# A change to a kernel

A Trainium2 kernel in Tile for eight cores. Each change is traced through the code before it is run; then its result is given, and at the end why.

## The inputs

From the reference program:

~~~python
D_MODEL = 1024
BATCH = 1
SEQ = 256
DEPTH = 2
N_MIXERS = 4
D_FF = 2816
N_MOD = 9
EPS = 1e-6
Q_BLOCK = 128
GRID_W = 64
POOL_WINDOWS = (2, 4, 8, 16)
N_POOL = len(POOL_WINDOWS)
POOL_GROUP = D_MODEL // N_POOL
DIFF_HEADS = 8
DIFF_HEAD_DIM = D_MODEL // DIFF_HEADS // 2
DIFF_V_DIM = 2 * DIFF_HEAD_DIM
ROPE_THETA = 500000.0
ROT_DIM = DIFF_HEAD_DIM // 4
GQA_HEADS = 8
GQA_KV_HEADS = 2
GQA_HEAD_DIM = D_MODEL // GQA_HEADS
GQA_GROUP = GQA_HEADS // GQA_KV_HEADS
GQA_Q_DIM = GQA_HEADS * GQA_HEAD_DIM
GQA_KV_DIM = GQA_KV_HEADS * GQA_HEAD_DIM
AXIAL_THETA = 10000.0
AXIAL_DIM = GQA_HEAD_DIM // 2
CONV_WIDTH = 3
kernel_name = "hybrid_interleaved_adaln_encoder"
_drawn_inputs = setup_float32
def setup_float32(seed: int = 0) -> dict:
    key = jax.random.key(0)
    ks = jax.random.split(key, 24)
    def nrm(k, shape, scale):
        return jax.random.normal(k, shape, jnp.float32) * scale
    D = D_MODEL
    return {
        "x": nrm(ks[0], (BATCH, SEQ, D), 1.0),
        "c": nrm(ks[1], (BATCH, D), 1.0),
        "mod_w": nrm(ks[2], (DEPTH, D, N_MOD * D), 0.5 * D ** -0.5),
        "mod_b": nrm(ks[3], (DEPTH, N_MOD * D), 0.02),
        "norm_g": 1.0 + nrm(ks[4], (DEPTH, 3, D), 0.1),
        "ffn_w_gu": nrm(ks[5], (DEPTH, 2, D, 2 * D_FF), D ** -0.5),
        "ffn_w_down": nrm(ks[6], (DEPTH, 2, D_FF, D), D_FF ** -0.5),
        "pool_w": nrm(ks[7], (N_POOL, POOL_GROUP, POOL_GROUP), POOL_GROUP ** -0.5),
        "pool_scale": 1.0 + nrm(ks[8], (D,), 0.1),
        "diff_w_qkv": nrm(ks[9], (D, 3 * D), D ** -0.5),
        "diff_lambda": nrm(ks[10], (4, DIFF_HEAD_DIM), 0.1),
        "diff_subln_g": 1.0 + nrm(ks[11], (DIFF_V_DIM,), 0.1),
        "diff_w_o": nrm(ks[12], (D, D), D ** -0.5),
        "gqa_w_qkv": nrm(ks[13], (D, GQA_Q_DIM + 2 * GQA_KV_DIM), D ** -0.5),
        "gqa_q_norm_g": 1.0 + nrm(ks[14], (GQA_HEAD_DIM,), 0.1),
        "gqa_k_norm_g": 1.0 + nrm(ks[15], (GQA_HEAD_DIM,), 0.1),
        "gqa_w_o": nrm(ks[16], (D, D), D ** -0.5),
        "conv_w_in": nrm(ks[17], (D, 3 * D), D ** -0.5),
        "conv_w": nrm(ks[18], (CONV_WIDTH, D), CONV_WIDTH ** -0.5),
        "conv_w_out": nrm(ks[19], (D, D), D ** -0.5),
        "final_g": 1.0 + nrm(ks[20], (D,), 0.1),
    }
def setup_float32(seed=0):
    import zlib
    import numpy as np
    out = dict(_drawn_inputs(seed))
    spreads = {}
    factors = {'diff_lambda': 2.956, 'diff_subln_g': 2.836}
    for name, (base, spread) in spreads.items():
        noise = np.random.default_rng([zlib.crc32(name.encode()), seed]).standard_normal(out[name].shape)
        drawn = base * np.exp(spread * noise) if base else spread * noise
        out[name] = __import__('jax').numpy.asarray(drawn.astype(out[name].dtype))
    for name, factor in factors.items():
        out[name] = (out[name] * factor).astype(out[name].dtype)
    return out
def setup_inputs():
    return {k: jnp.asarray(v).astype(jnp.bfloat16) for k, v in setup_float32(0).items()}
~~~

## The kernel

This version passes the check below. Parts that the changes do not touch are left out, as marked.

~~~python
import math
import ml_dtypes
import numpy as np
import concourse.bass as bass
from concourse import mybir
F32 = mybir.dt.float32
BF = mybir.dt.bfloat16
I32 = mybir.dt.int32
ACTF = mybir.ActivationFunctionType
OP = mybir.AluOpType
AX = mybir.AxisListType
CORES = ("core_a", "core_b", "hbm")
EPS = 1e-6
# ... lines 14 to 20 left out
        "diff_w_o": (CORES, None),
    }
def _tables():
    ident = np.eye(128, dtype=np.float32)
    rot = np.zeros((128, 128), np.float32)
    for b in (0, 64):
        for d in range(8):
# ... lines 28 to 34 stand in the diff
    sn = np.zeros((128, 256), np.float32)
    for b in (0, 64):
        for h in (0, 8):
            cs[b + h:b + h + 8] = np.cos(ang)
            sn[b + h:b + h + 8] = np.sin(ang)
    rope = np.concatenate([cs, sn], axis=1)
    pool = np.zeros((8, 2, 96), np.float32)
    for r in range(8):
        for s in range(2):
            t = 128 * s + 16 * r + np.arange(16)
            for g, w in enumerate((2, 4, 8, 16)):
                cnt = np.clip(t + w // 2, 0, 256) - np.clip(t - w // 2, 0, 256)
                pool[r, s, g * 16:(g + 1) * 16] = 1.0 / cnt
            tw = 128 * s + 16 * r - 8 + np.arange(32)
            pool[r, s, 64:96] = (tw >= 0) & (tw < 256)
# ... lines 50 to 55 stand in the diff
    cb_np, rope_np, pool_np = _tables()
    cb_d = nc.inline_tensor(cb_np, name="cb_tab")
    rope_d = nc.inline_tensor(rope_np, name="rope_tab")
    pool_d = nc.inline_tensor(pool_np, name="pool_tab")
    pid_s = nc.sync.partition_id()
    pid_v = nc.vector.partition_id()
    with (
        tc.sbuf_pool(name="wt", bufs=1) as W,
        tc.sbuf_pool(name="wk", bufs=2) as K,
        tc.psum_pool(name="ps", bufs=3) as PS,
    ):
        def wt(shape, dt, name, tag=None):
            return W.tile(shape, dt, name=name, tag=tag or name)
        def ps_gu(shape=(128, 512), dt=F32):
            return PS.tile(list(shape), dt, name="gu", tag="gu", bufs=3)
        def ps_y(shape=(128, 512), dt=F32):
            return PS.tile(list(shape), dt, name="yp", tag="yp", bufs=3)
        def ps_r(shape=(128, 512), dt=F32):
            return PS.tile(list(shape), dt, name="rd", tag="rd", bufs=2)
        x_sb = wt([128, 2, 1024], BF, "x_sb", "wg11")
        xn = wt([128, 2, 1024], BF, "xn", "wu11")
        xTp = wt([128, 8, 272], BF, "xTp", "wd11")
# ... lines 78 to 84 stand in the diff
        subg = wt([128, 1], BF, "subg")
        MP = ((0, 16), (16, 32), (48, 24))
        modw = [[None] * 3, [None] * 3]
        wg = [[None, None], [None, None]]
        wu = [[None, None], [None, None]]
        wd = [[None, None], [None, None]]
        late = {}
        def q_mod(l, i):
            b, n = MP[i]
            modw[l][i] = t = wt([128, n * 128], BF, f"modw{l}{i}", f"modw{i}")
            h = n * 64 if n > 16 else n * 128
            for k in range(0, n * 128, h):
                yield h * 128 * 2 / 3.3e5, t[:, k:k + h], ins["mod_w"][l][:, b * 128 + k:b * 128 + k + h]
        def q_gu(l, j, which):
            src = ins["ffn_w_gu"][l][j].rearrange("(c p) f -> p c f", p=128)
            t = (wg, wu)[which]
            t[l][j] = wt([128, 8, FF], BF, f"w{which}{l}{j}", f"w{'gu'[which]}{l}{j}")
            for k in range(0, 8, 4):
                yield 1.1, t[l][j][:, k:k + 4, :], src[:, k:k + 4, bass.ds(pid_s * FF + 2816 * which, FF)]
        def q_d(l, j):
            src = ins["ffn_w_down"][l][j]
# ... lines 106 to 111 stand in the diff
        def q_qkv():
            qsrc = ins["diff_w_qkv"].rearrange("(c p) f -> p c f", p=128)
            late["wqkv"] = t = wt([128, 8, 3, 128], BF, "wqkv")
            for i in range(3):
                yield 1.46, t[:, :, i, :], qsrc[:, :, bass.ds(pid_s * 128 + 1024 * i, 128)]
        def q_att():
            late["rope"] = t = wt([128, 512], F32, "rope")
            yield 0.8, t[:], rope_d[:, :]
            late["wo"] = t = wt([128, 1024], BF, "wo")
            yield 0.8, t[:], ins["diff_w_o"][:, :]
        def stream(*gens):
            for key, g in gens:
                for item in g:
                    yield key, item
                done.add(key)
        done = set()
        def pull(gen, budget=1e9, until=None, gate=None):
            while budget > 0 and (until is None or until not in done):
                got = next(gen, None)
                if got is None:
                    break
                _, (cost, o, i) = got
                ld = nc.sync.dma_start(out=o, in_=i)
                budget -= cost
                if gate is not None:
# ... lines 137 to 163 stand in the diff
        rs_out = [[wt([128, 8, 8, rs_w[i]], BF, f"rs{i}{s}") for s in range(2)] for i in range(5)]
        ag_out = [[wt([128, 8, 8, 16], BF, f"ag{i}{s}") for s in range(2)] for i in range(4)]
        fin_out = [wt([128, 1024], BF, f"fo{s}") for s in range(2)]
        shared = [t[:] for t in fin_out] + [t[:] for a in rs_out + ag_out + m_out for t in a]
# ... lines 168 to 198 stand in the diff
                n = MP[i][1]
                p = ps_r()
# ... lines 201 to 208 stand in the diff
                v.tensor_reduce(out=mod[l][:, b0:b0 + n], in_=m_out[l][i][:].rearrange("p r b -> p b r"),
                                axis=AX.X, op=OP.add)
                src = pt[l][:, b0:b0 + n]
                v.tensor_tensor(out=mod[l][:, b0:b0 + n], in0=mod[l][:, b0:b0 + n], in1=src, op=OP.add)
                for f, k in ((make_A, 0),) if i == 0 else ((make_G, 0), (make_A, 1), (make_G, 1)) if i == 1 else ((make_A, 2), (make_G, 2)):
                    f(l, k)
            v.memset(xTp[:, :, 0:8], 0.0)
            v.memset(xTp[:, :, 264:272], 0.0)
            v.memset(h0[:, :, 0:8], 0.0)
# ... lines 218 to 242 stand in the diff
            def blk(l, j):
                return mod[l][:, 8 * j:8 * j + 8]
            A = [[wt([128, 8], F32, f"A{l}{n}") for n in range(3)] for l in range(2)]
            B = [[blk(l, 3 * n) for n in range(3)] for l in range(2)]
            Gt = [[wt([128, 8], F32, f"G{l}{n}") for n in range(3)] for l in range(2)]
            def make_A(l, n):
                v.scalar_tensor_tensor(out=A[l][n][:], in0=blk(l, 3 * n + 1), scalar=1.0, in1=gT[l][n],
                                       op0=OP.add, op1=OP.mult)
            def make_G(l, n):
                g = blk(l, 3 * n + 2)
                if n == 1 and l == 0:
                    v.tensor_tensor(out=Gt[l][n][:], in0=g, in1=pscale, op=OP.mult)
                else:
                    v.tensor_scalar(out=Gt[l][n][:], in0=g, scalar1=0.5 if n != 1 else 1.0, scalar2=None, op0=OP.mult)
            mod_done(0, 0)
            def affine(eng, out, in_, a, b):
                if eng is sc:
# ... lines 260 to 278 stand in the diff
                    p = ps_gu()
                    ex = K.tile([128, n], F32, name="ex", tag="ex", bufs=3)
                    for k, w in enumerate((wg[l][j], wu[l][j])):
# ... lines 282 to 293 stand in the diff
                        for f in range(3):
                            m = 96 if f == 2 else 128
# ... lines 296 to 338 stand in the diff
                yield from norm_gather(xc[s][:], l, n, i, s)
            def final_chain(s):
                xc[s] = reduce_add(rs_out[4][s], xc[s][:], 16)
                h = K.tile([128, 8, 16], BF, name="hs", tag="hs", bufs=4)
                yield from norm(xc[s][:], 16, fing, None, h[:])
                p = ps_gu((16, 8, 128), BF)
                for c in range(8):
# ... lines 346 to 353 stand in the diff
                pw = late["pw"]
# ... lines 355 to 363 stand in the diff
                t16 = K.tile([128, 2, 16], F32, name="t16", tag="t16")
                v.tensor_tensor(out=t2[:, :, 1:32], in0=h[:, :, 0:31], in1=h[:, :, 1:32], op=OP.add)
                v.tensor_tensor(out=t4[:, :, 2:31], in0=t2[:, 2:8, 1:30], in1=t2[:, 2:8, 3:32], op=OP.add)
                v.tensor_tensor(out=t8[:, :, 4:29], in0=t4[:, 2:6, 2:27], in1=t4[:, 2:6, 6:31], op=OP.add)
                v.tensor_tensor(out=t16[:], in0=t8[:, 2:4, 4:20], in1=t8[:, 2:4, 12:28], op=OP.add)
                d = K.tile([128, 8, 16], F32, name="pd", tag="pd")
                parts = (t2[:, 0:2, 8:24], t4[:, 0:2, 8:24], t8[:, 0:2, 8:24], t16[:])
                for g in range(4):
                    v.tensor_tensor(out=d[:, 2 * g:2 * g + 2, :], in0=parts[g],
                                    in1=pinv[s][:, g, :].unsqueeze(1).to_broadcast([128, 2, 16]), op=OP.mult)
                db = K.tile([128, 8, 16], BF, name="pdb", tag="pdb")
                v.tensor_tensor(out=db[:], in0=d[:], in1=h[:, :, 8:24], op=OP.subtract)
                yield
                p = ps_r((128, 8, 16))
                for g in range(4):
                    for e in range(2):
                        for k in range(2):
                            pe.matmul(p[:, 2 * g + e, :], lhsT=pw[:, 2 * g + k, e * 128:(e + 1) * 128],
# ... lines 382 to 433 stand in the diff
            need("att")
            wqkv, rope, wo = late["wqkv"], late["rope"], late["wo"]
            lprod = K.tile([128, 2, 64], F32, name="lprod")
            lsum = K.tile([128, 2], F32, name="lsum")
            lexp = K.tile([128, 2], F32, name="lexp")
            nlam = wt([128, 1], F32, "nlam")
            lv = lamb[:].rearrange("p (a b d) -> p a b d", a=2, b=2)
            v.tensor_tensor(out=lprod[:], in0=lv[:, :, 0, :], in1=lv[:, :, 1, :], op=OP.mult)
            v.tensor_reduce(out=lsum[:], in_=lprod[:], axis=AX.X, op=OP.add)
            sc.activation(out=lexp[:], in_=lsum[:], func=ACTF.Exp)
            v.tensor_tensor(out=nlam[:], in0=lexp[:, 1:2], in1=lexp[:, 0:1], op=OP.subtract)
            v.tensor_scalar(out=nlam[:], in0=nlam[:], scalar1=-LAM_INIT, scalar2=None, op0=OP.add)
            qz = [wt([128, 2, 128], BF, f"qz{s}") for s in range(2)]
            kz = wt([128, 256], BF, "kz")
            vz = [wt([128, 128], BF, f"vz{s}") for s in range(2)]
            gsub = wt([128, 1], F32, "gsub")
            v.tensor_scalar(out=gsub[:], in0=subg[:], scalar1=1.0 - LAM_INIT, scalar2=None, op0=OP.mult)
            for s in range(2):
                v.memset(qz[s][:], 0.0)
            def qkv(s):
                hc = hcols(2, s)
                p = ps_gu()
                for i in range(2):
                    for c in range(8):
                        pe.matmul(p[:, i * 128:(i + 1) * 128], lhsT=wqkv[:, c, i, :], rhs=hc(c), start=c == 0, stop=c == 7)
# ... lines 459 to 464 stand in the diff
                vt = K.tile([128, 128], BF, name="vt", tag="vt")
                sc.activation(out=vt[:], in_=pv[:, 0:128], func=ACTF.Copy)
                pvt = ps_y((128, 128), BF)
                pe.transpose(pvt[:], vt[:], ident)
                v.tensor_copy(out=vz[s][:], in_=pvt[:])
                pr = ps_r((128, 2, 128))
                pe.matmul(pr[:], lhsT=rotT, rhs=qk[:], start=True, stop=True)
                cs = rope[:, s * 128:s * 128 + 128].unsqueeze(1).to_broadcast([128, 2, 128])
                sn = rope[:, 256 + s * 128:256 + s * 128 + 128].unsqueeze(1).to_broadcast([128, 2, 128])
                t1 = K.tile([128, 2, 128], F32, name="qt1", tag="hw")
                t2 = K.tile([128, 2, 128], F32, name="qt2", tag="t2")
                v.tensor_tensor(out=t1[:], in0=qk[:], in1=cs, op=OP.mult)
                v.tensor_tensor(out=t2[:], in0=pr[:], in1=sn, op=OP.mult)
                v.tensor_tensor(out=kz[:, s * 128:s * 128 + 128], in0=t1[:, 1, :], in1=t2[:, 1, :], op=OP.add)
                for h in range(2):
                    q = slice(64 * h, 64 * h + 64)
                    v.tensor_tensor(out=qz[s][q, h, :], in0=t1[q, 0, :], in1=t2[q, 0, :], op=OP.add)
            def attend(s):
                p = ps_gu((128, 2, 256))
# ... lines 484 to 490 stand in the diff
                    sc.activation(out=P[:, h, :], in_=p[:, h, :], func=ACTF.Exp, bias=nm[:, h:h + 1],
# ... lines 492 to 518 stand in the diff
                    for h in range(2):
# ... lines 520 to 542 stand in the diff
~~~

## The check

Each version is built for the chip and then run in the instruction-level simulator with its race detector on. The run must end, and the outputs must be finite and agree with the reference within bounds. A version can fail by a data race, a semaphore race, a deadlock, NaN or inf, wrong values, a read of memory that it has not written, or a refusal by the build. The simulator fills memory that was never written with NaN and refuses most reads of bytes that still belong to an earlier tile. Tile gives a tile its slot at its first write; tiles of one tag take their slots in the order in which the code first writes them, while other ready work may be reordered; a deadlock over slots is found when the kernel is built.

## Change 1, to the kernel above

~~~diff
--- before.py
+++ after.py
@@ -28,7 +28,13 @@
             rot[b + d, b + d + 8] = -1.0
             rot[b + d + 8, b + d] = 1.0
     cb = np.concatenate([ident, rot.T, np.full((128, 128), 1.0 / 1024, np.float32),
-                         np.full((128, 128), 1.0 / 128, np.float32)], axis=1)
+                         np.full((128, 128), 1.0 / 128, np.float32), np.zeros((128, 256), np.float32)], axis=1)
+    left = np.float32(EPS)
+    for k in range(3):
+        part = np.float32(ml_dtypes.bfloat16(left))
+        cb[k, 512:640] = part
+        left = np.float32(left - part)
+    cb[0:3, 640:768] = 1.0
     inv = 1.0 / (500000.0 ** (np.arange(0, 16, 2, dtype=np.float64) / 16))
     ang = np.arange(256)[None, :] * inv[:, None]
     cs = np.ones((128, 256), np.float32)
@@ -50,6 +56,10 @@
     pool = np.repeat(pool.reshape(8, 1, 192), 128, axis=1).reshape(1024, 192)
     return cb.astype(ml_dtypes.bfloat16), rope, np.ascontiguousarray(pool)
 def kernel(tc, ins, outs):
+    E = mybir.EngineType
+    with tc.manual_schedule(engines={E.PE, E.DVE, E.Activation, E.Pool, E.SP}):
+        _body(tc, ins, outs)
+def _body(tc, ins, outs):
     nc = tc.nc
     v, sc, pe, gp = nc.vector, nc.scalar, nc.tensor, nc.gpsimd
     G = [list(range(8))]
@@ -78,7 +88,7 @@
         h0 = wt([128, 8, 272], BF, "h0", "wqkv")
         c_sb = wt([128, 1], BF, "c_sb")
         lamb = wt([128, 256], BF, "lamb")
-        cb = wt([128, 512], BF, "cb")
+        cb = wt([128, 768], BF, "cb")
         tr1 = wt([128, 128], BF, "tr1")
         tr2 = wt([128, 128], BF, "tr2")
         poolt = wt([128, 192], F32, "poolt")
@@ -106,6 +116,10 @@
             t = wd[l][j] = wt([128, 3, 1024], BF, f"wd{l}{j}")
             yield 1.56, t[:, 0:2, :], src[0:256, :].rearrange("(a p) d -> p a d", p=128)
             yield 0.6, t[0:96, 2, :], src[256:352, :]
+        def q_small():
+            yield 0.3, poolt[:], pool_d[bass.ds(pid_s * 128, 128), :]
+            yield 0.2, lamb[:], ins["diff_lambda"].rearrange("a d -> (a d)").partition_broadcast(128)
+            yield 0.1, subg[:], ins["diff_subln_g"].rearrange("(p a) -> p a", a=1)
         def q_pool():
             late["pw"] = t = wt([128, 8, 256], BF, "pw")
             yield 1.6, t[:], ins["pool_w"].rearrange("g (k p) e -> p (g k) e", p=128)
@@ -137,27 +151,30 @@
                     tc.add_manual_dep(ld.ins, gate.ins.name,
                                       mybir.DependencyInfo(mybir.DependencyClass.Sync, mybir.DependencyReason.DATA),
                                       reason="the send goes first")
-        nc.sync.dma_start(out=c_sb[:], in_=ins["c"].rearrange("a p -> p a"))
-        for a in range(2):
-            nc.sync.dma_start(out=x_sb[:, a, :], in_=ins["x"][0][a * 128:(a + 1) * 128, :])
+        nc.sync.dma_start(out=x_sb[:, 0, :], in_=ins["x"][0][0:128, :])
+        sc.dma_start(out=c_sb[:], in_=ins["c"].rearrange("a p -> p a"))
+        nc.sync.dma_start(out=x_sb[:, 1, :], in_=ins["x"][0][128:256, :])
         sc.dma_start(out=cb[:], in_=cb_d[:, :])
+        first = stream((None, q_mod(0, 0)), (None, q_gu(0, 0, 0)))
+        pull(first)
         sc.dma_start(out=tr1[0:72, :], in_=ins["mod_b"][0].rearrange("(b p) -> b p", p=128))
         sc.dma_start(out=tr1[72:120, :], in_=ins["norm_g"].rearrange("l n (c p) -> (l n c) p", p=128))
-        first = stream((None, q_mod(0, 0)), (None, q_gu(0, 0, 0)))
-        pull(first)
+        sc.dma_start(out=tr2[0:72, :], in_=ins["mod_b"][1].rearrange("(b p) -> b p", p=128))
+        sc.dma_start(out=tr2[72:80, :], in_=ins["pool_scale"].rearrange("(c p) -> c p", p=128))
+        sc.dma_start(out=tr2[80:88, :], in_=ins["final_g"].rearrange("(c p) -> c p", p=128))
         rest = stream(("gu00", q_gu(0, 0, 1)), ("m01", q_mod(0, 1)), ("wd00", q_d(0, 0)), ("m02", q_mod(0, 2)),
+                      ("small", q_small()),
                       ("pw", q_pool()), ("gu01", q_gu(0, 1, 0)), ("gu01", q_gu(0, 1, 1)), ("wd01", q_d(0, 1)),
                       ("m10", q_mod(1, 0)), ("gu10", q_gu(1, 0, 0)), ("gu10", q_gu(1, 0, 1)), ("m11", q_mod(1, 1)),
                       ("wd10", q_d(1, 0)), ("m12", q_mod(1, 2)),
                       ("qkv", q_qkv()), ("att", q_att()), ("gu11", q_gu(1, 1, 0)), ("gu11", q_gu(1, 1, 1)),
                       ("wd11", q_d(1, 1)), ("end", iter(())))
-        sc.dma_start(out=tr2[0:72, :], in_=ins["mod_b"][1].rearrange("(b p) -> b p", p=128))
-        sc.dma_start(out=tr2[72:80, :], in_=ins["pool_scale"].rearrange("(c p) -> c p", p=128))
-        sc.dma_start(out=tr2[80:88, :], in_=ins["final_g"].rearrange("(c p) -> c p", p=128))
         ident = cb[:, 0:128]
         rotT = cb[:, 128:256]
         ones_d = cb[:, 256:384]
         ones_e = cb[:, 384:512]
+        eps3 = cb[0:3, 512:640]
+        one3 = cb[0:3, 640:768]
         m_in = [[wt([128, n], F32, f"m_in{l}{i}") for i, (_, n) in enumerate(MP)] for l in range(2)]
         m_out = [[wt([128, 8, n], F32, f"m_out{l}{i}") for i, (_, n) in enumerate(MP)] for l in range(2)]
         rs_w = [32, 16, 16, 16, 16]
@@ -168,31 +185,29 @@
         nsem = len(shared)
         with tc.collective(replica_groups=G, shared_outs=shared, sems=nsem) as cc:
             sems = list(cc.sems)
-            def send(out, src, budget=0.0, until=None, **kw):
+            def send(out, src, last, budget=0.0, until=None, **kw):
                 s = sems.pop(0)
                 inc = cc.remote_dma_broadcast_einops(out, src, remote_sem=s, **kw)
-                pull(rest, budget, until, gate=cc.last_trigger)
+                pull(rest, budget, until, gate=last)
                 cc.wait_inc(s, inc, acquire=[out])
-            def gather(out, src, budget=2.9):
-                send(out, src, repeat="R p c w -> S p R c w", budget=budget)
-            def scatter(out, src, budget=2.9):
-                send(out, src, rearrange="R p S c w -> S p R c w", budget=budget)
+            def gather(out, src, last, budget=2.9):
+                send(out, src, last, repeat="R p c w -> S p R c w", budget=budget)
+            def scatter(out, src, last, budget=2.9):
+                send(out, src, last, rearrange="R p S c w -> S p R c w", budget=budget)
             def need(key):
                 pull(rest, until=key)
-            def rsqrt(out, in_, scale=1.0):
-                w = in_.shape[-1]
-                m = K.tile([128, w], F32, name="nm_", tag=f"nm{w}")
+            def rsqrt(out, m):
+                w = m.shape[-1]
                 a = K.tile([128, w], F32, name="na_", tag=f"na{w}")
-                if scale == 1.0:
-                    v.tensor_scalar(out=m[:], in0=in_, scalar1=EPS, scalar2=None, op0=OP.add)
-                else:
-                    v.tensor_scalar(out=m[:], in0=in_, scalar1=scale, scalar2=EPS, op0=OP.mult, op1=OP.add)
-                v.tensor_scalar(out=out.bitcast(I32), in0=m[:].bitcast(I32), scalar1=-0.5, scalar2=1594953887.0,
+                v.tensor_scalar(out=out.bitcast(I32), in0=m.bitcast(I32), scalar1=-0.5, scalar2=1594953887.0,
                                 op0=OP.mult, op1=OP.add)
                 v.tensor_tensor(out=a[:], in0=out, in1=out, op=OP.mult)
-                v.tensor_tensor(out=a[:], in0=a[:], in1=m[:], op=OP.mult)
+                v.tensor_tensor(out=a[:], in0=a[:], in1=m, op=OP.mult)
                 v.scalar_tensor_tensor(out=a[:], in0=a[:], scalar=-2.25330509, in1=a[:], op0=OP.add, op1=OP.mult)
                 v.scalar_tensor_tensor(out=out, in0=a[:], scalar=2.28251872, in1=out, op0=OP.add, op1=OP.mult)
+            junk = wt([128, 2], F32, "junk")
+            v.memset(junk[:], 0.0)
+            sc.activation(out=junk[:], in_=junk[:], func=ACTF.Silu)
             cact = wt([128, 1], BF, "cact")
             sc.activation(out=cact[:], in_=c_sb[:], func=ACTF.Silu)
             def mod_part(l, i, **kw):
@@ -201,8 +216,8 @@
                 for b in range(n):
                     pe.matmul(p[:, b:b + 1], lhsT=modw[l][i][:, b * 128:(b + 1) * 128],
                               rhs=cact[:], start=True, stop=True)
-                v.tensor_copy(out=m_in[l][i][:], in_=p[:, 0:n])
-                send(m_out[l][i][:], m_in[l][i][:], repeat="R p b -> S p R b", **kw)
+                last = sc.activation(out=m_in[l][i][:], in_=p[:, 0:n], func=ACTF.Copy)
+                send(m_out[l][i][:], m_in[l][i][:], last, repeat="R p b -> S p R b", **kw)
             mod = [wt([128, 72], F32, f"mod{l}") for l in range(2)]
             def mod_done(l, i):
                 b0, n = MP[i]
@@ -218,25 +233,25 @@
             v.memset(h0[:, :, 264:272], 0.0)
             ss = wt([128, 2], F32, "ss")
             rst = wt([128, 2], F32, "rst")
-            for a in range(2):
-                sc.activation(out=xn[:, a, :], in_=x_sb[:, a, :], func=ACTF.Square, accum_out=ss[:, a:a + 1])
-            rsqrt(rst[:], ss[:], 1.0 / 1024)
+            sc.activation(out=xn[:, 0, :], in_=x_sb[:, 0, :], func=ACTF.Square, accum_out=ss[:, 0:1])
+            v.scalar_tensor_tensor(out=xn[:, 1, :], in0=x_sb[:, 1, :], scalar=1.0, in1=x_sb[:, 1, :],
+                                   op0=OP.mult, op1=OP.mult, accum_out=ss[:, 1:2])
+            v.tensor_scalar(out=ss[:], in0=ss[:], scalar1=1.0 / 1024, scalar2=EPS, op0=OP.mult, op1=OP.add)
+            rsqrt(rst[:], ss[:])
             for a in range(2):
                 v.tensor_scalar(out=xn[:, a, :], in0=x_sb[:, a, :], scalar1=rst[:, a:a + 1], scalar2=None, op0=OP.mult)
             mod_part(0, 0, budget=1e9, until="wd00")
-            xnp = []
-            for a in range(2):
-                p = ps_gu((128, 8, 128), BF)
-                for c in range(8):
-                    pe.transpose(p[:, c, :], xn[:, a, c * 128:(c + 1) * 128], ident)
-                xnp.append(p)
             pt = []
             for t, n in ((tr1, 120), (tr2, 88)):
                 p = ps_r((128, 1024), BF)
                 pe.transpose(p[:, 0:n], t[0:n, :], ident[0:n, 0:n])
                 s = wt([128, n], F32, f"pt{n}")
-                v.tensor_copy(out=s[:], in_=p[:, 0:n])
+                sc.activation(out=s[:], in_=p[:, 0:n], func=ACTF.Copy)
                 pt.append(s)
+            xnp = [ps_y((128, 4, 256), BF) for _ in range(2)]
+            for a in range(2):
+                for c in range(8):
+                    pe.transpose(xnp[c // 4][:, c % 4, a * 128:(a + 1) * 128], xn[:, a, c * 128:(c + 1) * 128], ident)
             gT = [[pt[0][:, 72 + (l * 3 + n) * 8:72 + (l * 3 + n) * 8 + 8] for n in range(3)] for l in range(2)]
             pscale = pt[1][:, 72:80]
             fing = pt[1][:, 80:88]
@@ -260,19 +275,19 @@
                     sc.activation(out=out, in_=in_, func=ACTF.Identity, scale=a, bias=b)
                 else:
                     v.tensor_scalar(out=out, in0=in_, scalar1=a, scalar2=b, op0=OP.mult, op1=OP.add)
-            for s in range(2):
-                for c in range(8):
-                    affine((sc, v)[c % 2], h0[:, c, 8 + 128 * s:136 + 128 * s],
-                           xnp[s][:, c, :], A[0][0][:, c:c + 1], B[0][0][:, c:c + 1])
-            for a in range(2):
-                p = ps_y((128, 8, 128), BF)
-                for c in range(8):
-                    pe.transpose(p[:, c, :], x_sb[:, a, c * 128:(c + 1) * 128], ident)
-                v.tensor_copy(out=xTp[:, :, 8 + 128 * a:136 + 128 * a], in_=p[:])
-            xw = [wt([128, 8, 32], F32, f"xw{s}") for s in range(2)]
-            for s in range(2):
-                v.tensor_copy(out=xw[s][:], in_=xTp[:, :, bass.ds(pid_v * 16 + 128 * s, 32)])
-            def ffn_up(hch, n, l, j):
+            for c in range(8):
+                affine((sc, v)[c % 2], h0[:, c, 8:264], xnp[c // 4][:, c % 4, :], A[0][0][:, c:c + 1], B[0][0][:, c:c + 1])
+            xw = [wt([128, 8, 32], BF, f"xw{s}") for s in range(2)]
+            def windows():
+                for a in range(2):
+                    p = ps_y((128, 8, 128), BF)
+                    for c in range(8):
+                        pe.transpose(p[:, c, :], x_sb[:, a, c * 128:(c + 1) * 128], ident)
+                    v.tensor_copy(out=xTp[:, :, 8 + 128 * a:136 + 128 * a], in_=p[:])
+                for s in range(2):
+                    v.tensor_copy(out=xw[s][:], in_=xTp[:, :, bass.ds(pid_v * 16 + 128 * s, 32)])
+            def ffn_gen(hch, n, l, j, ns, i_rs, s, budget=2.9, acts=(0, 2, 4, 6), until=None):
+                need(f"gu{l}{j}")
                 hid = K.tile([128, 3, n], BF, name="hid", tag=f"hid{n}")
                 for f in range(3):
                     m = 96 if f == 2 else 128
@@ -282,12 +297,15 @@
                         for c in range(8):
                             pe.matmul(p[0:m, k * n:(k + 1) * n], lhsT=w[:, c, f * 128:f * 128 + m], rhs=hch(c),
                                       start=c == 0, stop=c == 7)
-                    sc.activation(out=ex[0:m, :], in_=p[0:m, 0:n], func=ACTF.Silu)
+                        if k == 0:
+                            sc.activation(out=ex[0:m, :], in_=p[0:m, 0:n], func=ACTF.Silu)
+                            yield
                     v.tensor_tensor(out=hid[0:m, f, :], in0=ex[0:m, :], in1=p[0:m, n:2 * n], op=OP.mult)
-                return hid
-            def ffn_down(hid, ys, n, l, j, gate, cps):
+                    yield
+                need(f"wd{l}{j}")
                 w = 32 if n == 144 else 16
-                for cp in cps:
+                ys = K.tile([128, 8, 8, w], BF, name="ys", tag="ys")
+                for cp in range(4):
                     p = ps_y()
                     for h in range(2):
                         c = 2 * cp + h
@@ -296,43 +314,54 @@
                             pe.matmul(p[:, h * n:(h + 1) * n], lhsT=wd[l][j][0:m, f, c * 128:(c + 1) * 128],
                                       rhs=hid[0:m, f, :], start=f == 0, stop=f == 2)
                     for h in range(2):
-                        evac(h, ys, p[:, h * n:(h + 1) * n], 2 * cp + h, gate, w)
-            def evac(h, ys, src, c, gate, w):
+                        last = evac(2 * cp + h in acts, ys, p[:, h * n:(h + 1) * n], 2 * cp + h, Gt[l][ns], w)
+                    if cp == 3:
+                        scatter(rs_out[i_rs][s][:], ys[:], last, budget)
+                    yield
+            def evac(act, ys, src, c, gate, w):
                 view = bass.AP(src.tensor, src.offset, [list(src.ap[0]), [16, 8], [1, w]])
-                if h == 0:
-                    sc.activation(out=ys[:, :, c, :], in_=view, func=ACTF.Copy, scale=gate[:, c:c + 1])
-                else:
-                    v.tensor_scalar(out=ys[:, :, c, :], in0=view, scalar1=gate[:, c:c + 1], scalar2=None, op0=OP.mult)
+                if act:
+                    return sc.activation(out=ys[:, :, c, :], in_=view, func=ACTF.Copy, scale=gate[:, c:c + 1])
+                return v.tensor_scalar(out=ys[:, :, c, :], in0=view, scalar1=gate[:, c:c + 1], scalar2=None, op0=OP.mult)
+            def reduce_psum(rs, w, extra=None):
+                p = ps_r((128, 8, w))
+                if extra is not None:
+                    pe.matmul(p[:], lhsT=ident, rhs=extra, start=True, stop=False)
+                for r in range(8):
+                    pe.matmul(p[:], lhsT=ident, rhs=rs[:, r, :, :], start=r == 0 and extra is None, stop=r == 7)
+                return p
             def reduce_add(rs, x_old, w):
-                p = ps_r((128, 8, w))
-                for r in range(8):
-                    pe.matmul(p[:], lhsT=ident, rhs=rs[:, r, :, :], start=r == 0, stop=r == 7)
-                x = K.tile([128, 8, w], F32, name="xr", tag=f"xr{w}", bufs=4 if w == 16 else 2)
+                p = reduce_psum(rs, w)
+                x = K.tile([128, 8, w], F32, name="xr", tag=f"xr{w}", bufs=4)
                 v.tensor_tensor(out=x[:], in0=p[:], in1=x_old, op=OP.add)
                 return x
             def bc_c(t, w):
                 return t.unsqueeze(2).to_broadcast([128, 8, w])
-            def norm(x, w, a, b, out):
+            def norm(x, w, a, b, out, sq_act=False):
                 sq = K.tile([128, 8, w], BF, name="sq", tag=f"sq{w}")
-                v.tensor_tensor(out=sq[:], in0=x, in1=x, op=OP.mult)
-                yield
-                p = ps_r((128, w))
-                for c in range(8):
-                    pe.matmul(p[:], lhsT=ones_d, rhs=sq[:, c, :], start=c == 0, stop=c == 7)
+                if sq_act:
+                    sc.activation(out=sq[:], in_=x, func=ACTF.Square)
+                else:
+                    v.tensor_tensor(out=sq[:], in0=x, in1=x, op=OP.mult)
                 xa = K.tile([128, 8, w], F32, name="xa", tag=f"xa{w}")
                 v.tensor_tensor(out=xa[:], in0=x, in1=bc_c(a, w), op=OP.mult)
+                p = ps_r((128, w))
+                pe.matmul(p[:], lhsT=eps3, rhs=one3[:, 0:w], start=True, stop=False)
+                yield
+                for c in range(8):
+                    pe.matmul(p[:], lhsT=ones_d, rhs=sq[:, c, :], start=False, stop=c == 7)
                 r = K.tile([128, w], F32, name="rs", tag=f"rs{w}")
                 rsqrt(r[:], p[:])
+                yield
                 rb = r[:].unsqueeze(1).to_broadcast([128, 8, w])
                 if b is None:
-                    v.tensor_tensor(out=out, in0=xa[:], in1=rb, op=OP.mult)
-                else:
-                    v.tensor_tensor(out=xa[:], in0=xa[:], in1=rb, op=OP.mult)
-                    v.tensor_tensor(out=out, in0=xa[:], in1=b, op=OP.add)
+                    return v.tensor_tensor(out=out, in0=xa[:], in1=rb, op=OP.mult)
+                v.tensor_tensor(out=xa[:], in0=xa[:], in1=rb, op=OP.mult)
+                return v.tensor_tensor(out=out, in0=xa[:], in1=b, op=OP.add)
             def norm_gather(x, l, n, i, s):
                 h = K.tile([128, 8, 16], BF, name="hs", tag="hs", bufs=4)
-                yield from norm(x, 16, A[l][n][:], bc_c(B[l][n], 16), h[:])
-                gather(ag_out[i][s][:], h[:])
+                last = yield from norm(x, 16, A[l][n][:], bc_c(B[l][n], 16), h[:])
+                gather(ag_out[i][s][:], h[:], last)
             xc = [None, None]
             def chain(i_rs, s, l, n, i):
                 xc[s] = reduce_add(rs_out[i_rs][s], xc[s][:], 16)
@@ -346,8 +375,8 @@
                     pe.transpose(p[:, c, :], h[:, c, :], ident)
                 ft = K.tile([16, 8, 128], BF, name="ft", tag="ys")
                 sc.activation(out=ft[:, 0:4, :], in_=p[:, 0:4, :], func=ACTF.Copy)
-                v.tensor_copy(out=ft[:, 4:8, :], in_=p[:, 4:8, :])
-                send(fin_out[s][:], ft[:].rearrange("p c d -> p (c d)"), repeat="R p f -> S (R p) f")
+                last = v.tensor_copy(out=ft[:, 4:8, :], in_=p[:, 4:8, :])
+                send(fin_out[s][:], ft[:].rearrange("p c d -> p (c d)"), last, repeat="R p f -> S (R p) f")
             pinv = [poolt[:, 96 * s:96 * s + 64].rearrange("p (g t) -> p g t", g=4) for s in range(2)]
             pmask = [poolt[:, 96 * s + 64:96 * s + 96] for s in range(2)]
             def pool_chain(s):
@@ -355,9 +384,14 @@
                 bm = wt([128, 8, 32], F32, f"bm{s}")
                 v.tensor_tensor(out=bm[:], in0=bc_c(B[0][1], 32),
                                 in1=pmask[s].unsqueeze(1).to_broadcast([128, 8, 32]), op=OP.mult)
-                x1 = reduce_add(rs_out[0][s], xw[s][:], 32)
+                x1 = reduce_psum(rs_out[0][s], 32, xw[s][:])
                 h = K.tile([128, 8, 32], F32, name="hw", tag="hw")
-                yield from norm(x1[:], 32, A[0][1][:], bm[:], h[:])
+                xk = K.tile([128, 8, 16], F32, name="xk", tag="xk")
+                g = norm(x1[:], 32, A[0][1][:], bm[:], h[:], sq_act=True)
+                next(g)
+                sc.activation(out=xk[:], in_=x1[:, :, 8:24], func=ACTF.Copy)
+                yield
+                yield from g
                 t2 = K.tile([128, 8, 32], F32, name="t2", tag="t2")
                 t4 = K.tile([128, 6, 32], F32, name="t4", tag="t4")
                 t8 = K.tile([128, 4, 32], F32, name="t8", tag="t8")
@@ -382,52 +416,46 @@
                                       rhs=db[:, 2 * g + k, :], start=k == 0, stop=k == 1)
                 x2 = K.tile([128, 8, 16], F32, name="x2", tag="x2")
                 v.tensor_tensor(out=x2[:], in0=p[:], in1=bc_c(Gt[0][1][:], 16), op=OP.mult)
-                v.tensor_tensor(out=x2[:], in0=x2[:], in1=x1[:, :, 8:24], op=OP.add)
+                v.tensor_tensor(out=x2[:], in0=x2[:], in1=xk[:], op=OP.add)
                 xc[s] = x2
                 yield from norm_gather(x2[:], 0, 2, 0, s)
             def hcols(i, s):
                 return lambda c: ag_out[i][s][:, :, c, :]
-            def step(g):
-                if g is not None:
+            def run(*order):
+                for g in order:
                     next(g, None)
-            def finish(g):
-                if g is not None:
-                    for _ in g:
-                        pass
-            def ffn(hch, n, l, j, ns, i_rs, s, prev, budget=2.9):
-                need(f"gu{l}{j}")
-                hid = ffn_up(hch, n, l, j)
-                step(prev)
-                need(f"wd{l}{j}")
-                ys = K.tile([128, 8, 8, 32 if n == 144 else 16], BF, name="ys", tag="ys")
-                ffn_down(hid, ys, n, l, j, Gt[l][ns], (0, 1))
-                finish(prev)
-                ffn_down(hid, ys, n, l, j, Gt[l][ns], (2, 3))
-                scatter(rs_out[i_rs][s][:], ys[:], budget)
-            mod_part(0, 1, budget=1e9, until="m02")
-            nc.sync.dma_start(out=poolt[:], in_=pool_d[bass.ds(pid_s * 128, 128), :])
-            sc.dma_start(out=lamb[:], in_=ins["diff_lambda"].rearrange("a d -> (a d)").partition_broadcast(128))
-            sc.dma_start(out=subg[:], in_=ins["diff_subln_g"].rearrange("(p a) -> p a", a=1))
+            def pair(f, ch):
+                run(f, f, ch, f, ch, f, ch, f, f)
+                for _ in f:
+                    pass
+            fa = ffn_gen(lambda c: h0[:, c, 0:144], 144, 0, 0, 0, 0, 0, 4.0)
+            run(*[fa] * 6)
+            mod_part(0, 1, budget=1e9, until="small")
             mod_done(0, 1)
-            ffn(lambda c: h0[:, c, 0:144], 144, 0, 0, 0, 0, 0, None, 4.0)
+            windows()
+            run(*[fa] * 4)
+            fb = ffn_gen(lambda c: h0[:, c, 128:272], 144, 0, 0, 0, 0, 1, acts=range(8))
+            run(*[fb] * 6)
+            need("m02")
             mod_part(0, 2)
+            need("pw")
+            pa = pool_chain(0)
+            run(pa, fb, pa, fb, fb, fb, pa)
             mod_done(0, 2)
-            ca = pool_chain(0)
-            ffn(lambda c: h0[:, c, 128:272], 144, 0, 0, 0, 0, 1, ca)
-            cbn = pool_chain(1)
-            ffn(hcols(0, 0), 128, 0, 1, 2, 1, 0, cbn)
+            pb = pool_chain(1)
+            run(pb, pa, pb, pa, pa)
+            fa = ffn_gen(hcols(0, 0), 128, 0, 1, 2, 1, 0)
+            run(pb, pb, fa, fa, pb, fa, pb, fa, fa, fa)
             need("m10")
             mod_part(1, 0)
+            run(*[fa] * 4)
             mod_done(1, 0)
-            ca = chain(1, 0, 1, 0, 1)
-            ffn(hcols(0, 1), 128, 0, 1, 2, 1, 1, ca)
+            pair(ffn_gen(hcols(0, 1), 128, 0, 1, 2, 1, 1), chain(1, 0, 1, 0, 1))
             need("m11")
             mod_part(1, 1)
             mod_done(1, 1)
-            cbn = chain(1, 1, 1, 0, 1)
-            ffn(hcols(1, 0), 128, 1, 0, 0, 2, 0, cbn)
-            ca = chain(2, 0, 1, 1, 2)
-            ffn(hcols(1, 1), 128, 1, 0, 0, 2, 1, ca)
+            pair(ffn_gen(hcols(1, 0), 128, 1, 0, 0, 2, 0), chain(1, 1, 1, 0, 1))
+            pair(ffn_gen(hcols(1, 1), 128, 1, 0, 0, 2, 1), chain(2, 0, 1, 1, 2))
             need("m12")
             mod_part(1, 2)
             mod_done(1, 2)
@@ -459,6 +487,7 @@
                 pv = ps_y()
                 for c in range(8):
                     pe.matmul(pv[:, 0:128], lhsT=wqkv[:, c, 2, :], rhs=hc(c), start=c == 0, stop=c == 7)
+                yield
                 qk = K.tile([128, 2, 128], BF, name="qk", tag="qk")
                 sc.activation(out=qk[:, 0, :], in_=p[:, 0:128], func=ACTF.Copy, scale=0.125)
                 v.tensor_copy(out=qk[:, 1, :], in_=p[:, 128:256])
@@ -484,7 +513,9 @@
                 for h in range(2):
                     pe.matmul(p[:, h, :], lhsT=qz[s][:, h, :], rhs=kz[:], start=True, stop=True)
                 nm = K.tile([128, 2], F32, name="nm", tag="nm")
-                v.tensor_reduce(out=nm[:], in_=p[:], axis=AX.X, op=OP.max, negate=True)
+                for h in range(2):
+                    v.tensor_reduce(out=nm[:, h:h + 1], in_=p[:, h, :], axis=AX.X, op=OP.max, negate=True)
+                yield
                 P = K.tile([128, 2, 256], BF, name="P", tag="xa32")
                 sm = K.tile([128, 2], F32, name="sm", tag="sm")
                 for h in range(2):
@@ -492,27 +523,31 @@
                                   accum_out=sm[:, h:h + 1])
                 rc = K.tile([128, 2], F32, name="rc", tag="rc")
                 v.reciprocal(out=rc[:], in_=sm[:])
-                v.tensor_tensor(out=rc[:, 1:2], in0=rc[:, 1:2], in1=nlam[:], op=OP.mult)
                 dg = K.tile([128, 2, 128], BF, name="dg", tag="dg")
-                for h in range(2):
-                    v.tensor_scalar(out=dg[:, h, :], in0=ident, scalar1=rc[:, h:h + 1], scalar2=None, op0=OP.mult)
+                v.tensor_scalar(out=dg[:, 0, :], in0=ident, scalar1=rc[:, 0:1], scalar2=None, op0=OP.mult)
+                v.tensor_scalar(out=dg[:, 1, :], in0=ident, scalar1=rc[:, 1:2], scalar2=nlam[:], op0=OP.mult, op1=OP.mult)
+                yield
                 pa = ps_gu((128, 2, 128))
                 for k in range(2):
                     for h in range(2):
                         pe.matmul(pa[:, k, :], lhsT=P[:, h, k * 128:(k + 1) * 128], rhs=dg[:, h, :], start=h == 0, stop=h == 1)
                 aT = K.tile([128, 2, 128], BF, name="aT", tag="aT")
                 v.tensor_copy(out=aT[:], in_=pa[:])
+                yield
                 po = ps_r((128, 128))
                 for k in range(2):
                     pe.matmul(po[:], lhsT=vz[k][:], rhs=aT[:, k, :], start=k == 0, stop=k == 1)
                 oq = K.tile([128, 128], BF, name="oq", tag="oq")
                 sc.activation(out=oq[:], in_=po[:], func=ACTF.Square)
-                pm = ps_r((128, 128))
-                pe.matmul(pm[:], lhsT=ones_e, rhs=oq[:], start=True, stop=True)
+                yield
+                pm = ps_y((128, 128))
+                pe.matmul(pm[:], lhsT=eps3, rhs=one3, start=True, stop=False)
+                pe.matmul(pm[:], lhsT=ones_e, rhs=oq[:], start=False, stop=True)
                 ro = K.tile([128, 128], F32, name="ro", tag="ro")
                 rsqrt(ro[:], pm[:])
                 on = K.tile([128, 128], BF, name="on", tag="on")
                 v.scalar_tensor_tensor(out=on[:], in0=po[:], scalar=gsub[:], in1=ro[:], op0=OP.mult, op1=OP.mult)
+                yield
                 y = K.tile([128, 8, 8, 16], BF, name="ys", tag="ys")
                 for cp in range(4):
                     p = ps_y()
@@ -520,23 +555,26 @@
                         c = 2 * cp + h
                         pe.matmul(p[:, h * 128:(h + 1) * 128], lhsT=wo[:, c * 128:(c + 1) * 128], rhs=on[:], start=True, stop=True)
                     for h in range(2):
-                        evac(h, y, p[:, h * 128:(h + 1) * 128], 2 * cp + h, Gt[1][1], 16)
-                scatter(rs_out[3][s][:], y[:])
-            cbn = chain(2, 1, 1, 1, 2)
-            step(cbn)
-            qkv(0)
-            finish(cbn)
-            qkv(1)
-            attend(0)
-            attend(1)
-            junk = K.tile([128, 2], F32, name="junk")
+                        last = evac(h == 0, y, p[:, h * 128:(h + 1) * 128], 2 * cp + h, Gt[1][1], 16)
+                scatter(rs_out[3][s][:], y[:], last)
+            qa = qkv(0)
+            run(qa)
+            cb2 = chain(2, 1, 1, 1, 2)
+            run(cb2, cb2, cb2, cb2)
+            run(qa)
+            qb = qkv(1)
+            run(qb, qb)
+            aa, ab = attend(0), attend(1)
+            run(aa, ab, aa, ab)
             sc.activation(out=junk[:], in_=nlam[:].to_broadcast([128, 2]), func=ACTF.Silu)
+            for _ in range(5):
+                run(aa, ab)
             ca = chain(3, 0, 1, 2, 3)
-            finish(ca)
-            cbn = chain(3, 1, 1, 2, 3)
-            ffn(hcols(3, 0), 128, 1, 1, 2, 4, 0, cbn)
+            run(*[ca] * 4)
+            pair(ffn_gen(hcols(3, 0), 128, 1, 1, 2, 4, 0), chain(3, 1, 1, 2, 3))
             ca = final_chain(0)
-            ffn(hcols(3, 1), 128, 1, 1, 2, 4, 1, ca)
+            pair(ffn_gen(hcols(3, 1), 128, 1, 1, 2, 4, 1), ca)
             nc.sync.dma_start(out=outs[0][0][0:128, :], in_=fin_out[0][:])
-            finish(final_chain(1))
+            for _ in final_chain(1):
+                pass
             nc.sync.dma_start(out=outs[0][0][128:256, :], in_=fin_out[1][:])
~~~

### Trace

1. Hunks in order.
- `_tables`: `cb` goes from 512 to 768 columns, with an EPS split on rows 0 to 2 and a block of ones.
- `kernel` wraps `_body` in `tc.manual_schedule` for five engines.
- `cb` tile becomes [128, 768]; `q_small` is added; start-up DMAs are reordered.
- `send`/`gather`/`scatter` take `last` as gate; `rsqrt` loses its EPS step and tag `nm{w}`; `junk` moves to `W`.
- `mod_part`, `pt`: copies move to ACT.
- `ss`: column 1 moves to DVE with `accum_out`; `xnp` uses two "yp" banks.
- `windows()`: `xw` becomes BF.
- `ffn_gen`, `qkv`, `attend` become interleaved generators; `reduce_psum` keeps x1 in "rd"; `xk` is new; `pm` moves to "yp".
- The main sequence is rewritten with `run` and `pair`.

2. EPS rows. `left` starts at 1e-6 and three bf16 parts are peeled off, so rows 0 to 2 of columns 512:640 sum to EPS. `cb[0:3, 640:768] = 1.0` follows. `pe.matmul(p[:], lhsT=eps3, rhs=one3[:, 0:w], start=True...)` contracts 3 rows to [128, w] for w = 16 or 32, within the 128 columns of `one3`. The eight `ones_d` matmuls follow with `start=False`, stop at c=7. Mean plus EPS results, replacing the removed addition. The single DMA `cb[:]` fills all 768 columns first.

3. Could the 3-row and 128-row matmuls collide in one bank? The Trainium skill puts the hazard on different row tiles running at once. Both operands start at partition 0, and the full-height matmul uses that row group as well, so these are not disjoint row tiles.

4. `rsqrt(r[:], p[:])` now reads PSUM through `m.bitcast(I32)`. Each DVE instruction has one PSUM input: in the second product `a` is SBUF and `m` is PSUM. fp32 reads are 4-byte aligned. The `ss` path applies scale and EPS before its call.

5. Start-up. ACT fills `ss[:, 0:1]`, and `v.scalar_tensor_tensor(... accum_out=ss[:, 1:2])` fills the other column. Inputs are the same SBUF rows, so both start in one quadrant. Does the accumulator add, or combine by op1, a multiply? ACT's accumulator adds; the Trainium skill does not say which operation this DVE form takes. No printed line settles it, so it remains a risk, not a finding.

6. `xnp`: [128, 4, 256] bf16 is 2048 bytes, one bank. c=0 a=0 writes `xnp[0][:,0,0:128]`; c=7 a=1 writes `xnp[1][:,3,128:256]`. `affine` then reads 256 columns into `h0[:, c, 8:264]`. Widths agree. Two of three "yp" slots are used, and all readers are traced before `windows()`.

7. Weights and their reads. `mod_part(0, 0, ..., until="wd00")` pulls gu00, m01, wd00 and the first m02 half. `mod_part(0, 1, until="small")` pulls the other m02 half, poolt, lamb and subg, and the first pw item as it marks "small" done. `pool_chain` reads `poolt` afterwards. `Gt[0][0]` is written by `mod_done(0, 1)`, after six steps of `fa` (2 yields for each of 3 f) and before its first `evac`. `A[0][1]` and `Gt[0][1]` come from there as well; `A[0][2]` from `mod_done(0, 2)`, before pa's fourth resume, which reads it.

8. Shared W slots. `h0` holds "wqkv", `x_sb` "wg11", `xn` "wu11", `xTp` "wd11". If a load were traced before the last old read, SP would stall at it until that read, and for ever if the read needed a load behind it on SP. fa's scatter with budget 4.0 pulls three or four gu01 items only. `fb` runs six steps, its last `h0` reads, before any later pull. qkv comes after m12 in `rest`, and gu11 and wd11 after that; `x_sb` and `xTp` end in `windows()`. Closed.

9. The ffn bank. With n=144, k=0 writes 0:144, ACT applies Silu, then k=1 writes 144:288 of the same bank. Its `start` clears bits, not data, and the first group is finished and read by then. Tile serializes accesses to a bank by different engines. `hid` reads 144:288 after k=1. `ex` has three slots, one open at a time; "gu" has one open p per generator.

10. "rd", two slots, under fixed order: can a first write precede the release it needs? In `pa`, resume 1 takes x1 and the norm p; `sq`, `xa` and `xk` finish x1 in that resume. Resume 2 reads p, resume 3 ends with `db`. Then `run(pb, pa, pb, pa, pa)`: pb resume 1 takes x1b (released by xk) and p_b, open until pb resume 2. pa resume 4 writes the pool p into x1b's slot, reads it into `x2`, then `norm` writes its eps matmul to another "rd" tile. p_b is still open and its remaining matmuls come later on PE. Would a strict ring choose p_b's slot? That would be a cycle; but Tile allocates from a pool of free slots, and the pool p's only reader `v.tensor_tensor(out=x2[:], in0=p[:]...` is already traced. That slot serves. Closed on free-slot allocation.

11. Other pa/pb steps. pb resume 2 closes p_b; pa 5 and 6 reach the gather. Then `run(pb, pb, fa, fa, pb, fa, pb, fa, fa, fa)` gives pb resumes 3 to 6 and fa six. `fa` starts after the gather of `ag_out[0][0]`. Four more `fa` steps reach the scatter at cp=3. `pair` gives f six steps and ch three; a chain ends on its third. `hs` has 4 slots, `x2` and `xk` two for two halves.

12. `reduce_psum` with `extra`: `xw` is bf16 [128, 8, 32], 256 columns, legal with bf16 `ident`; x was bf16 already, so nothing is lost. `x1` is read by ACT and DVE, one PSUM input each.

13. Attention. `qkv(0)` holds one "gu" and one "yp" across cb2, which uses "rd". aa and ab each hold one "gu" p. Step 4 gives `po` of both halves, filling "rd"; `pm` is in "yp", so nothing else asks for "rd" until `on` reads `po`. Seven resumes cover six pieces each. P, dg, aT, oq, on have two slots for two halves. `tensor_scalar` with rc and nlam multiplies both, both fp32, replacing the removed rc product.

14. Sends. 6 mod, 10 rs, 8 ag and 2 final give 26 semaphores, equal to `len(shared)`. Each has its own semaphore and `cc.wait_inc` stays. `last` comes back through `return` in `evac` and `norm`. The new gate only delays prefetches after the producer; it does not carry data for the send. Core order is identical, and each send precedes its wait in the text.

15. Space. `cb` grows 512 bytes, `xk` adds 1024, while `xw` loses 1024, `xr32` 2048 and the `nm{w}` tiles vanish; no growth overall.

16. Weighing. No certain fault was met. The riskiest new access is the norm eps matmul of pa while p_b is open; it closes by the x2 read that frees the pool p. The residue is the DVE accumulator's operation. The forecast is a pass.

Verdict before the run: it passes the check (chance of passing: 76 in 100).

### Result

The version passed the check.

## Why change 1 passed

A near version read memory that it had not written, or went out of bounds:

~~~text
concourse.bass_interp.WorkerFailure: Worker process crashed during simulation: 1 (exit code 1), 2 (exit code 1), 3 (exit code 1), 4 (exit code 1), 5 (exit code 1), 6 (exit code 1), 7 (exit code 1), 8 (exit code 1)
Worker 1 raised RuntimeError: Attempt to read data for sbuf tensor A02_252 (id: 66) accessed memory that's uninitialized
(The other workers' errors are in this exception's `raised`, and on stderr.)
~~~

From that version to this one:

~~~diff
--- before.py
+++ after.py
@@ -441,12 +441,10 @@
             need("pw")
             pa = pool_chain(0)
-            run(pa, fb, pa, fb, fb, fb, pa, pa)
+            run(pa, fb, pa, fb, fb, fb, pa)
             mod_done(0, 2)
             pb = pool_chain(1)
-            run(pb, pa, pb, pa, pb, pa)
+            run(pb, pa, pb, pa, pa)
             fa = ffn_gen(hcols(0, 0), 128, 0, 1, 2, 1, 0)
-            run(pb)
-            run(pb)
-            run(fa, fa, pb, fa, pb, fa, fa, fa, pb, pb)
+            run(pb, pb, fa, fa, pb, fa, pb, fa, fa, fa)
             need("m10")
             mod_part(1, 0)
~~~

The easiest place to break is where the pool chain meets the third modulation part. `A[0][2]` is written by `make_A(0, 2)`, which runs only inside `mod_done(0, 2)`.

Its first reader is in `pool_chain`. Resume 1 ends at the `yield` after `xk`, resume 2 at norm's second `yield`, and resume 3 after `db`. Resume 4 enters `norm_gather(x2[:], 0, 2, 0, s)`. Before its first `yield`, norm issues `v.tensor_tensor(out=xa[:], in0=x, in1=bc_c(a, w), op=OP.mult)` with `a` equal to `A[0][2]`.

The near version ran `run(pa, fb, pa, fb, fb, fb, pa, pa)`, four resumes of `pa`, before `mod_done(0, 2)`. The read therefore came first in the traced code, so no earlier write existed to wait for. The message names `A02_252`, which fits `f"A{l}{n}"` for l=0, n=2. It does not name the instruction; likely it is that `xa` multiply.

This version resumes `pa` three times, and `run(pb, pa, pb, pa, pa)` makes the fourth resume after `mod_done(0, 2)`. The rule comes from the code and the message: a tile must be written, in traced order, before it is read.

On a chip. No chip run of this version is shown, and a pass in the simulator leaves that open.

The trace in hindsight. The forecast was right. Step 7 decided it: "`A[0][2]` from `mod_done(0, 2)`, before pa's fourth resume, which reads it". The recount agrees, with three resumes before that call and the fourth after. Step 16 ranked the norm eps matmul as riskiest, but the near run broke at the access of step 7. 

The pass settles, for the simulator only, the open accumulator question of step 5: the DVE `accum_out` gives values within bounds. It also bears out step 10, which rested on free-slot allocation: the build found no slot cycle while `p_b` stayed open.

To carry over. When generators are interleaved by hand with setup calls, count the resumes of each one up to the call that writes a tile, and check that the piece which first reads that tile is traced after it.
